# A change to a kernel

A Trainium2 kernel in raw Bass. Each change is traced through the code before it is run; then its result is given, and at the end why.

## The inputs

From the reference program:

~~~python
D_MODEL = 1024
BATCH = 1
SEQ = 1024
DEPTH = 1
DEC_BATCH = 8
DEC_SEQ = 4
PAST_LEN = 2048
PAGE_SIZE = 128
N_META = 16
RET_HEADS = 4
RET_DK = 128
RET_DV = 128
RET_CHUNK = 128
MLA_HEADS = 4
Q_LORA = 384
KV_LORA = 256
QK_NOPE = 128
QK_ROPE = 64
V_DIM = 128
D_FF = 2816
CONV_W = 3
ATTN_BLOCK = 128
ROPE_THETA = 10000.0
EPS = 1e-6
RET_W = RET_HEADS * RET_DV
MLA_W = MLA_HEADS * V_DIM
MIX_W = RET_W + MLA_W
SOFTMAX_SCALE = (QK_NOPE + QK_ROPE) ** -0.5
IN_WIDTHS = (RET_HEADS * RET_DK, RET_HEADS * RET_DK, RET_W, RET_W, Q_LORA, KV_LORA, QK_ROPE)
IN_W = sum(IN_WIDTHS)
IN_SPLITS = tuple(int(s) for s in np.cumsum(IN_WIDTHS)[:-1])
kernel_name = 'hybrid_retention_mla_convffn_step'
_drawn_inputs = setup_inputs
def setup_inputs(seed: int = 0) -> dict:
    key = jax.random.key(seed)
    ks = jax.random.split(key, 24)
    n_pages = PAST_LEN // PAGE_SIZE
    n_used = DEC_BATCH * n_pages
    n_pool = n_used + n_used // 4
    def nrm(k, shape, scale=1.0):
        return jax.random.normal(k, shape, jnp.float32) * scale
    page_table = jax.random.permutation(ks[6], n_pool)[:n_used].reshape(DEC_BATCH, n_pages).astype(jnp.int32)
    return {
        'x_prompt': nrm(ks[0], (BATCH, SEQ, D_MODEL)),
        'x_sample': nrm(ks[1], (DEC_BATCH, DEC_SEQ, D_MODEL)),
        'cache_kv_latent': nrm(ks[2], (DEPTH, n_pool, PAGE_SIZE, KV_LORA)),
        'cache_k_rope': nrm(ks[3], (DEPTH, n_pool, PAGE_SIZE, QK_ROPE)),
        'state_retention': nrm(ks[4], (DEPTH, DEC_BATCH, RET_HEADS, RET_DK, RET_DV), 0.3),
        'state_ffn_conv': nrm(ks[5], (DEPTH, DEC_BATCH, CONV_W - 1, 2 * D_FF)),
        'page_table': page_table,
        'meta_tokens': nrm(ks[7], (N_META, D_MODEL)),
        'g_mix': 1.0 + nrm(ks[8], (DEPTH, D_MODEL), 0.01),
        'w_in': nrm(ks[9], (DEPTH, D_MODEL, IN_W), D_MODEL ** -0.5),
        'g_q': 1.0 + nrm(ks[10], (DEPTH, Q_LORA), 0.01),
        'w_uq': nrm(ks[11], (DEPTH, Q_LORA, MLA_HEADS * (QK_NOPE + QK_ROPE)), Q_LORA ** -0.5),
        'g_kv': 1.0 + nrm(ks[12], (DEPTH, KV_LORA), 0.01),
        'w_uk': nrm(ks[13], (DEPTH, KV_LORA, MLA_HEADS, QK_NOPE), KV_LORA ** -0.5),
        'w_uv': nrm(ks[14], (DEPTH, KV_LORA, MLA_HEADS, V_DIM), KV_LORA ** -0.5),
        'w_out': nrm(ks[15], (DEPTH, MIX_W, D_MODEL), MIX_W ** -0.5),
        'g_ffn': 1.0 + nrm(ks[16], (DEPTH, D_MODEL), 0.01),
        'w_up': nrm(ks[17], (DEPTH, D_MODEL, 2 * D_FF), D_MODEL ** -0.5),
        'conv_w': nrm(ks[18], (DEPTH, CONV_W, 2 * D_FF), CONV_W ** -0.5),
        'conv_b': nrm(ks[19], (DEPTH, 2 * D_FF), 0.01),
        'w_down': nrm(ks[20], (DEPTH, D_FF, D_MODEL), D_FF ** -0.5),
        'g_final': 1.0 + nrm(ks[21], (D_MODEL,), 0.01),
    }
def setup_inputs(seed=0):
    import zlib
    import numpy as np
    out = dict(_drawn_inputs(seed))
    spreads = {}
    factors = {'cache_k_rope': 4.216,
     'g_mix': 3.979,
     'g_q': 8.0,
     'g_kv': 5.921,
     'g_ffn': 5.739,
     'conv_b': 8.0,
     'g_final': 5.492}
    for name, (base, spread) in spreads.items():
        noise = np.random.default_rng([zlib.crc32(name.encode()), seed]).standard_normal(out[name].shape)
        drawn = base * np.exp(spread * noise) if base else spread * noise
        out[name] = __import__('jax').numpy.asarray(drawn.astype(out[name].dtype))
    for name, factor in factors.items():
        out[name] = (out[name] * factor).astype(out[name].dtype)
    return out
~~~

## The kernel

This version passes the check below. Parts that the changes do not touch are left out, as marked.

~~~python
from contextlib import ExitStack, contextmanager
import numpy as np
import concourse.bass as bass
from concourse import mybir
F32 = mybir.dt.float32
F32R = mybir.dt.float32r
I32 = mybir.dt.int32
# ... lines 8 to 13 stand in the diff
DEC_B, DEC_T, META, SEQ = 8, 4, 16, 1024
NS = DEC_B * DEC_T
T0 = NS + META
TOK = T0 + SEQ
PROMPT0 = NS
TP = META + SEQ
NT = 1 + SEQ // P
H, DK = 4, 128
QL, KVL, RO = 384, 256, 64
QK = DK + RO
F = 2816
NF = F // P
PAST, PAGE = 2048, 128
NPAGE = PAST // PAGE
EPS = 1e-6
SCALE = float(QK) ** -0.5
GAMMA = [1.0 - 2.0 ** (-5 - h) for h in range(H)]
SCRATCH = {}
MASKED = -1.0e30
COLS = [(0, 358), (358, 358), (716, 356)]
def col0(j):
    return 0 if j == 0 else T0 + P * (j - 1)
def rows(j):
    return T0 if j == 0 else P
class Kit:
    def __init__(self, nc, whole):
        self.nc = nc
        self.whole = whole
        self.phase_sems = None
    def sb(self, ctx, name, shape, dt=F32):
        return ctx.enter_context(self.nc.sbuf_tensor("s_" + name, list(shape), dt))
    def ps(self, ctx, name, banks):
        return ctx.enter_context(self.nc.psum_tensor("p_" + name, [P, banks, 512], F32))
    def sem(self, name):
        if self.phase_sems is None:
            return self.whole.enter_context(self.nc.semaphore(name))
        handle = self.nc.alloc_semaphore(name=name)
        self.phase_sems.append(handle)
        return handle
    @contextmanager
    def phase(self):
# ... lines 55 to 59 left out
        for n in nums:
            if spans and spans[-1][1] == n:
                spans[-1][1] = n + 1
            else:
                spans.append([n, n + 1])
# ... lines 65 to 71 left out
def split_product(pe, out, hi_w, lo_w, hi_x, lo_x, first, last):
    pe.matmul(out, hi_w, hi_x, start=first, stop=False)
    pe.matmul(out, hi_w, lo_x, start=False, stop=False)
    return pe.matmul(out, lo_w, hi_x, start=False, stop=last)
def store_rows(eng, j, sample_dst, prompt_dst, src, sem):
    n = 0
    if j == 0:
        eng.dma_start(sample_dst[0:NS, :], src[0:NS]).then_inc(sem, 16)
        eng.dma_start(prompt_dst[0:META, :], src[NS:T0]).then_inc(sem, 16)
        n = 2
    else:
        r = META + P * (j - 1)
# ... lines 84 to 86 left out
class NormTurn:
# ... lines 88 to 101 left out
    def bank(self, j, b):
# ... lines 103 to 135 left out
    def hi(self, act, j):
        n, c0 = rows(j), col0(j)
        for b in range(2):
            act.wait_ge(self.turned, 2 * j + b + 1)
            act.activation(self.xh[:, 4 * b:4 * b + 4, c0:c0 + n], self.bank(j, b), ACT.Copy).then_inc(self.hi_out, 1)
    def lo(self, dve, j):
        n, c0 = rows(j), col0(j)
        for b in range(2):
            dve.wait_ge(self.hi_out, 2 * j + b + 1)
            dve.tensor_tensor(self.xl[:, 4 * b:4 * b + 4, c0:c0 + n], self.bank(j, b),
# ... lines 146 to 150 left out
def input_projection(kit, x, t, load_x, ident, xh, xl, gkv_row, gq_row, spill, outs):
    nc = kit.nc
    with ExitStack() as c:
# ... lines 154 to 202 left out
        for i in range(total):
            g, j = divmod(i, NT)
            slot_issued[i % 3] += (5 if j == 0 else 3) if GROUPS[g][0] == "kv" else 1
            issued.append(slot_issued[i % 3])
# ... lines 207 to 215 left out
        with nc.Block() as block:
            @block.sync
            def _(sp):
# ... lines 219 to 230 left out
                for i in range(total):
# ... lines 232 to 242 left out
                    n, c0 = rows(j), col0(j)
# ... lines 244 to 323 left out
            def _(dve):
                def rotate(i, z, heads, d, tab, a, b):
                    n = z.shape[0]
                    half = d // 2
                    cos = tab[0:n, 0, :].unsqueeze(1).to_broadcast([n, heads, d])
                    dve.tensor_tensor(a, z, cos, ALU.mult)
                    for to, of in ((0, half), (half, 0)):
                        sin = tab[0:n, 1, to:to + half].unsqueeze(1).to_broadcast([n, heads, half])
                        m = dve.tensor_tensor(b[:, :, to:to + half], z[:, :, of:of + half], sin, ALU.mult)
# ... lines 333 to 375 left out
            def _(pe):
# ... lines 377 to 379 left out
                for i in range(total):
# ... lines 381 to 389 left out
                    c0 = col0(j)
# ... lines 391 to 398 left out
def retention(kit, t, spill, state_in, state_out_p, state_out_s, ident, mh, ml):
    nc = kit.nc
    NZ = 4
    with ExitStack() as c:
# ... lines 403 to 420 left out
        score_b = kit.ps(c, "rt_score", 1)
# ... lines 422 to 426 left out
        S = {n: kit.sem("rt_" + n) for n in (
            "tables", "old", "eps_set", "turned", "q_out", "k_out", "scored", "kept", "out_done", "state_done",
            "summed", "rooted", "inverted", "scaled", "gated", "back", "hi_out", "lo_out", "state_set",
# ... lines 430 to 434 left out
        with nc.Block() as block:
            @block.sync
            def _(sp):
                def load(j):
                    for i, nm in enumerate(names):
                        sp.dma_start(zt[0:rows(j), j % NZ, i, :], spill[nm][col0(j):col0(j) + rows(j), :]
# ... lines 441 to 470 left out
            def _(act):
# ... lines 472 to 491 left out
                def hi_part(j):
                    n, c0 = rows(j), col0(j)
# ... lines 494 to 505 left out
            def _(dve):
                dve.wait_ge(S["tables"], 32)
                def k_part(j):
                    dve.wait_ge(S["turned"], 2 * j + 2)
                    if j >= 2:
                        dve.wait_ge(S["scored"], j - 1)
                    n = rows(j)
                    dve.tensor_copy(kf[:, j % 2, :, 0:n], heads(turn_b[:, 1, :])[:, :, 0:n]).then_inc(S["k_out"], 1)
                def keep_part(j):
                    n = rows(j)
                    dve.wait_ge(S["scored"], j + 1)
                    if j >= 2:
                        dve.wait_ge(S["out_done"], j - 1)
                    dve.tensor_tensor(pt[0:n, j % 2, :, 0:n], heads(score_b[0:n, 0, :])[:, :, 0:n],
# ... lines 520 to 532 left out
                def gate_part(j):
# ... lines 534 to 539 left out
                    dve.tensor_tensor(og[0:n, j % 2], heads(out_b[0:n, j % 2, :]),
                                      rs[0:n, j, :].unsqueeze(2).to_broadcast([n, H, DK]), ALU.mult
                                      ).then_inc(S["scaled"], 1)
                    dve.wait_ge(S["scaled"], j + 1)
                    dve.tensor_tensor(og[0:n, j % 2], og[0:n, j % 2], heads(zt[0:n, j % NZ, 3, :]), ALU.mult
                                      ).then_inc(S["gated"], 1)
                def lo_part(j):
                    n, c0 = rows(j), col0(j)
# ... lines 548 to 581 left out
            def _(pe):
# ... lines 583 to 603 left out
                for j in range(NT):
# ... lines 605 to 609 left out
                    for h in range(H):
                        m = pe.matmul(score_b[0:n, 0, h * P:h * P + n], kf[:, j % 2, h, 0:n], qf[:, j % 2, h, 0:n],
                                      start=True, stop=True)
                    m.then_inc(S["scored"], 1)
# ... lines 614 to 624 left out
                    if j >= 2:
                        pe.wait_ge(S["scaled"], j - 1)
# ... lines 627 to 629 left out
                    for h in range(H):
                        hd = slice(h * DK, (h + 1) * DK)
                        pe.matmul(out_b[0:n, j % 2, hd], pt[0:n, j % 2, h, 0:n], zt[0:n, j % NZ, 2, hd],
                                  start=True, stop=False, skip_group_check=True)
                        if j:
                            m = pe.matmul(out_b[0:n, j % 2, hd], qf[:, j % 2, h, 0:n], state[:, j % 2, h, :],
                                          start=False, stop=True, skip_group_check=True)
                        else:
                            for b in range(DEC_B):
                                m = pe.matmul(out_b[0:NS, j % 2, hd], q_own[:, h, b, :], s_old[:, b, h, :],
                                              start=False, stop=b == DEC_B - 1, skip_group_check=True)
# ... lines 641 to 653 left out
def latent_projections(kit, t, spill, x, ident, w_uv, w_uk, kn, vt, qn, qp, kp):
    nc = kit.nc
    NZ = 4
    with ExitStack() as c:
# ... lines 658 to 667 left out
        S = {n: kit.sem("lp_" + n) for n in (
            "w_uv", "w_uq", "w_uk", "rope", "turned", "turn_a", "turn_b", "proj", "proj_out", "pe_ready", "rotated", "added",
            "rturned", "r_out")}
        loaded = [kit.sem(f"lp_loaded{i}") for i in range(NZ)]
        items = [("v", j, None) for j in range(NT)]
        items += [("k", h, p) for h in range(H) for p in COLS] + [("q", h, p) for h in range(H) for p in COLS]
        with nc.Block() as block:
            @block.sync
            def _(sp):
                for j in range(NT):
# ... lines 678 to 688 left out
                    r = slice(col0(j), col0(j) + rows(j))
# ... lines 690 to 695 left out
            def _(act):
                def turn_out(j):
                    n, c0 = rows(j), col0(j)
# ... lines 699 to 702 left out
                for i, (kind, a, cols) in enumerate(items):
# ... lines 704 to 709 left out
                    else:
                        to = (kn if kind == "k" else qn)[:, a, cols[0]:cols[0] + cols[1]]
                        act.activation(to, proj_b[:, i % 3, 0:cols[1]], ACT.Copy).then_inc(S["proj_out"], 1)
            @block.vector
            def _(dve):
                def turn_out(j):
                    n, c0 = rows(j), col0(j)
                    dve.wait_ge(S["turned"], 2 * j + 2)
                    dve.tensor_copy(zf[:, 4, c0:c0 + n], turn_b[:, 1, 0:n])
                    dve.tensor_copy(kp[:, c0:c0 + n], turn_b[:, 1, P:P + n]).then_inc(S["turn_b"], 1)
                turn_out(0)
                dve.wait_ge(S["rope"], 16)
                def out_part(j):
                    n, c0 = rows(j), col0(j)
                    dve.wait_ge(S["rturned"], j + 1)
                    dve.tensor_copy(qp[:, :, c0:c0 + n], rturn_b[:, 0, 0:256].rearrange("p (a d) -> p a d", a=2)[:, :, 0:n]
                                    ).then_inc(S["r_out"], 1)
                for j in range(NT):
# ... lines 728 to 732 left out
                    half = RO // 2
# ... lines 734 to 736 left out
                    for to, of in ((0, half), (half, 0)):
                        m = dve.tensor_tensor(t2[0:n, s, :, to:to + half], z[:, :, of:of + half],
                                              rope[0:n, j, 1, to:to + half].unsqueeze(1).to_broadcast([n, H, half]),
# ... lines 740 to 747 left out
            def _(pe):
                def turn(j):
                    n = rows(j)
                    pe.wait_ge(loaded[j % NZ], 48 * (j // NZ + 1))
                    for b, blocks in enumerate(((0, 1, 2, 3), (4, 5))):
                        if j:
                            pe.wait_ge(S["turn_b"] if b else S["turn_a"], j)
                        for i, k in enumerate(blocks):
# ... lines 756 to 758 left out
                def rope_part(j):
                    n, c0 = rows(j), col0(j)
# ... lines 761 to 764 left out
                        m = pe.matmul(rope_b[0:n, j % 2, 0:H * RO], zf[:, k, c0:c0 + n], w_uq[:, k, :, DK:QK],
                                      start=k == 0, stop=k == 2)
                    m.then_inc(S["pe_ready"], 1)
                def rturn_part(j):
                    n = rows(j)
                    pe.wait_ge(S["added"], j + 1)
                    if j:
                        pe.wait_ge(S["r_out"], j)
                    for a in range(2):
                        m = pe.transpose(rturn_b[:, 0, a * P:a * P + n],
                                         t1[0:n, j % 2, 2 * a:2 * a + 2, :].rearrange("p h d -> p (h d)"),
                                         ident[0:n, 0:n])
                    m.then_inc(S["rturned"], 1)
                for i, (kind, a, cols) in enumerate(items):
                    if i + 1 < NT:
                        turn(i + 1)
                    if i < NT:
                        pe.wait_ge(S["turn_a"], i + 1)
                        pe.wait_ge(S["turn_b"], i + 1)
                    if i >= 3:
                        pe.wait_ge(S["proj_out"], i - 2)
                    if kind == "v":
                        n, c0 = rows(a), col0(a)
                        pe.wait_ge(S["w_uv"], 16)
                        for k in range(2):
                            m = pe.matmul(proj_b[0:n, i % 3, :], zf[:, 3 + k, c0:c0 + n],
                                          w_uv[:, k].rearrange("p h n -> p (h n)"), start=k == 0, stop=k == 1)
                    else:
                        pe.wait_ge(S["w_uk"], 16)
                        w, ks = (w_uk, (3, 4)) if kind == "k" else (w_uq, (0, 1, 2))
                        for k, zk in enumerate(ks):
                            m = pe.matmul(proj_b[:, i % 3, 0:cols[1]], w[:, k, a, 0:DK],
                                          zf[:, zk, cols[0]:cols[0] + cols[1]], start=k == 0, stop=k == len(ks) - 1)
                    m.then_inc(S["proj"], 1)
                    if i < NT:
                        rope_part(i)
                    if 1 <= i <= NT:
                        rturn_part(i - 1)
def prompt_attention(kit, t, ident, kn, vt, qn, qp, kp, mh, ml, qn_s, qp_s, pages):
    nc = kit.nc
    items = [(j, h) for j in range(NT) for h in range(H)]
# ... lines 806 to 811 stand in the diff
        sm = kit.sb(c, "pa_sm", [P, len(items), 4])
        score_b = kit.ps(c, "pa_score", 4)
        extra_b = kit.ps(c, "pa_extra", 1)
        out_b = kit.ps(c, "pa_out", 1)
        turn_b = kit.ps(c, "pa_turn", 2)
# ... lines 817 to 822 stand in the diff
        turns = []
        for i in range(len(items)):
            nb = geometry(i)[2]
            turns += [(i, b, min(b + 4, nb)) for b in range(0, nb, 4)]
        last_turn = {i: n for n, (i, _, _) in enumerate(turns)}
# ... lines 828 to 847 stand in the diff
            def _(pool):
                pool.memset(pr[:, :, 0:NS], 0.0).then_inc(S["zero"], 1)
                pool.tensor_copy(qn_s[:], qn[:, :, 0:NS])
                pool.tensor_copy(qp_s[:], qp[:, :, 0:NS])
                pool.wait_ge(pages.table, 16)
                for page in range(SEGP):
                    pages.load_pool(pool, 0, page)
            def copy_turn(n, eng):
                i, b0, b1 = turns[n]
                nq = geometry(i)[1]
                eng.wait_ge(S["turned"], n + 1)
                if i >= 2:
                    eng.wait_ge(S["out_done"], i - 1)
                runs = []
                if b0 == 0:
                    runs.append((0, 1, T0))
                    b0 = 1
                if b1 > b0:
                    runs.append((b0, b1, P))
                for x0, x1, nk in runs:
                    off = (x0 % 4) * P
                    src = turn_b[0:nk, n % 2, off:off + (x1 - x0) * P].rearrange("p (b q) -> p b q", q=P)[:, :, 0:nq]
                    dst = pt[0:nk, i % 2, x0:x1, 0:nq]
                    if n % 2 == 0:
                        m = nc.scalar.activation(dst, src, ACT.Copy)
                    else:
                        m = nc.vector.tensor_copy(dst, src)
                m.then_inc(S["act_out"] if n % 2 == 0 else S["dve_out"], 1)
            @block.scalar
            def _(act):
                def exp_part(i):
                    nq = geometry(i)[1]
# ... lines 880 to 887 stand in the diff
                    h, (q0, nq, _) = items[i][1], geometry(i)
                    act.wait_ge(S["out_done"], i + 1)
                    act.activation(mh[:, H + h, q0:q0 + nq], out_b[:, 0, 0:nq], ACT.Copy
                                   ).then_inc(S["hi_out"], 1)
                exp_part(0)
                for i in range(len(items)):
                    if i + 1 < len(items):
                        exp_part(i + 1)
                    for n in range(first_turn[i], last_turn[i] + 1):
                        if n % 2 == 0:
                            copy_turn(n, act)
                    if i:
                        hi_part(i - 1)
                hi_part(len(items) - 1)
            @block.vector
            def _(dve):
                dve.wait_ge(S["causal"], 16)
                dve.wait_ge(S["meta"], H)
                dve.tensor_copy(meta_s[:], extra_b[:, 0, 0:H * META].rearrange("p (h m) -> p h m", h=H)
                                ).then_inc(S["meta_out"], 1)
                dve.wait_ge(S["meta_out"], 1)
                def max_part(i):
                    j, nq = items[i][0], geometry(i)[1]
# ... lines 911 to 921 stand in the diff
                    if len(parts) == 2:
                        most = mx[0:nq, i, 2:3]
                        dve.tensor_tensor(most, mx[0:nq, i, 0:1], mx[0:nq, i, 1:2], ALU.max).then_inc(S["max_b"], 1)
                        dve.wait_ge(S["max_b"], i + 1 - H * (NT - 1))
                    dve.tensor_scalar(mx[0:nq, i, 3:4], most, -SCALE, None, ALU.mult).then_inc(S["max_c"], 1)
                def scale_part(i):
                    j, nq = items[i][0], geometry(i)[1]
                    dve.wait_ge(S["exped"], i + 1)
                    total = sm[0:nq, i, 0:1]
                    if j == NT - 1:
                        total = sm[0:nq, i, 2:3]
                        dve.tensor_tensor(total, sm[0:nq, i, 0:1], sm[0:nq, i, 1:2], ALU.add).then_inc(S["sum_a"], 1)
                        dve.wait_ge(S["sum_a"], i + 1 - H * (NT - 1))
                    dve.reciprocal(sm[0:nq, i, 3:4], total).then_inc(S["sum_b"], 1)
                    dve.wait_ge(S["sum_b"], i + 1)
                    p = pr[0:nq, i % 2, NS:T0 + P * j]
                    dve.tensor_scalar(p, p, sm[0:nq, i, 3:4], None, ALU.mult).then_inc(S["scaled"], 1)
                def lo_part(i):
                    h, (q0, nq, _) = items[i][1], geometry(i)
                    dve.wait_ge(S["hi_out"], i + 1)
                    dve.tensor_tensor(ml[:, H + h, q0:q0 + nq], out_b[:, 0, 0:nq],
                                      mh[:, H + h, q0:q0 + nq].bitcast(F32), ALU.subtract).then_inc(S["lo_out"], 1)
                max_part(0)
                for i in range(len(items)):
                    scale_part(i)
                    if i + 1 < len(items):
                        max_part(i + 1)
                    for n in range(first_turn[i], last_turn[i] + 1):
                        if n % 2:
                            copy_turn(n, dve)
                    if i:
                        lo_part(i - 1)
                lo_part(len(items) - 1)
            @block.tensor
            def _(pe):
                pe.wait_ge(S["zero"], 1)
                def meta_part():
                    q = slice(col0(NT - 1), col0(NT - 1) + P)
                    for h in range(H):
                        half = 64 * (h % 2)
                        out = extra_b[:, 0, h * META:(h + 1) * META]
                        if h:
                            pe.wait_ge(S["meta"], h)
                        pe.matmul(out, qn[:, h, q], kn[:, h, NS:T0], start=True, stop=False, skip_group_check=True)
                        m = pe.matmul(out, qp[half:half + 64, h // 2, q], kp[half:half + 64, NS:T0],
                                      start=False, stop=True, skip_group_check=True)
                        m.then_inc(S["meta"], 1)
                def score_part(i):
                    (j, h), (q0, nq, _) = items[i], geometry(i)
# ... lines 971 to 983 stand in the diff
                    pe.wait_ge(S["scaled"], i + 1)
                    for n in range(first_turn[i], last_turn[i] + 1):
                        _, b0, b1 = turns[n]
                        if n >= 2:
                            turn_out(pe, n - 2)
                        for b in range(b0, b1):
                            k0, nk = (0, T0) if b == 0 else (col0(b), P)
                            m = pe.transpose(turn_b[0:nk, n % 2, (b - b0) * P:(b - b0) * P + nq],
                                             pr[0:nq, i % 2, k0:k0 + nk], ident[0:nq, 0:nq])
                        m.then_inc(S["turned"], 1)
                def value_part(i):
                    h, (_, nq, nb) = items[i][1], geometry(i)
                    for n in range(first_turn[i], last_turn[i] + 1):
                        turn_out(pe, n)
                    if i:
                        pe.wait_ge(S["lo_out"], i)
                    for b in range(nb):
                        nk = T0 if b == 0 else P
                        m = pe.matmul(out_b[:, 0, 0:nq], vt[0:nk, b, h * DK:(h + 1) * DK], pt[0:nk, i % 2, b, 0:nq],
                                      start=b == 0, stop=b == nb - 1, skip_group_check=True)
                    m.then_inc(S["out_done"], 1)
                meta_part()
                score_part(0)
                for i in range(len(items)):
                    if i + 1 < len(items):
                        score_part(i + 1)
                    if i:
                        value_part(i - 1)
                    turn_part(i)
                value_part(len(items) - 1)
GB = 4
QR = 32
SP_B = 2
SEGP = 8
HALVES = NPAGE // SEGP
UP2 = 2
UNITS = SEGP // UP2
SEGS = (DEC_B // GB) * HALVES
SLOT_KV, SLOT_PE = SEGP * GB * KVL, SEGP * GB * RO
SEG_W = SLOT_KV + SLOT_PE
UNIT_W = 2 * (KVL // P + 1) * GB * UP2 * PAGE
class Pages:
    def __init__(self, kit, x, page_sb, slots):
        self.kit, self.x, self.page_sb = kit, x, page_sb
        self.kv = [s[:, 0:SLOT_KV].rearrange("p (g b c) -> p g b c", g=SEGP, b=GB) for s in slots]
        self.pe = [s[:, SLOT_KV:SEG_W].rearrange("p (g b c) -> p g b c", g=SEGP, b=GB) for s in slots]
# ... lines 1030 to 1035 left out
    def load(self, eng, s, p, batches, issuer):
        latents, ropes = self.x["cache_kv_latent"], self.x["cache_k_rope"]
        g, half = divmod(s, HALVES)
        for b in batches:
            at = (GB * g + b) * NPAGE + half * SEGP + p
            page = eng.value_load(self.page_sb[0:1, at:at + 1], min_val=0, max_val=latents.shape[1] - 1)
            for cache, dst in ((latents, self.kv), (ropes, self.pe)):
                eng.dma_start(dst[s % 2][:, p, b, :], cache[0, bass.ds(page, 1)].rearrange("a k c -> (a k) c")
                              ).then_inc(self.unit_in[issuer][s % 2][p // UP2], 16)
    def load_sync(self, sp, s, p):
        self.load(sp, s, p, range(SP_B), "sync")
# ... lines 1047 to 1051 left out
def decode_attention(kit, t, x, spill, ident, pages, keys_turned, w_uk, w_uv, qn_s, qp_s, mh, ml):
    nc = kit.nc
    UC_ = UP2 * PAGE
    with ExitStack() as c:
# ... lines 1056 to 1064 left out
        pr = kit.sb(c, "da_p", [P, SEGP * PAGE + DEC_T])
        pt = kit.sb(c, "da_pt", [P, SEGP + 1, P])
        mx = kit.sb(c, "da_mx", [P, SEGS, 5])
# ... lines 1068 to 1071 left out
        score_b = kit.ps(c, "da_score", 4)
        turn_b = kit.ps(c, "da_turn", 3)
        misc_b = kit.ps(c, "da_misc", 1)
        S = {n: kit.sem("da_" + n) for n in (
            "odd", "own", "own_v", "zero", "wt", "wt_out", "ql", "ql_out", "of", "of_out", "qpe_out",
            "filled", "left_act", "left_dve", "scored", "masked", "max_a", "max_b", "max_c", "max_d", "exped",
            "sum_a", "sum_b", "sum_c", "out_done", "taken", "normed", "oturned", "o_out", "uv", "hi_out", "lo_out")}
        fills = []
        place = {}
        for s in range(SEGS + 1):
            for u in range(UNITS):
# ... lines 1083 to 1085 left out
                if u == 1 and s:
                    place["probs", s - 1] = len(fills)
                    fills += [("probs", s - 1, b) for b in range(0, SEGP, 4)]
                    if (s - 1) % HALVES == HALVES - 1:
                        fills += [("probs", s - 1, SEGP)]
# ... lines 1091 to 1100 left out
        def scores_of(s):
            return score_b[:, 2 * (s % 2):2 * (s % 2) + 2, :].rearrange("p b n -> p (b n)")
        def empty(eng, n, copy):
            kind, s = fills[n][0:2]
            bank = n % 3
            eng.wait_ge(S["filled"], n + 1)
            if kind == "unit":
                _, _, u, cc, b = fills[n]
                q = s * UNITS + u
                if q >= 2:
                    eng.wait_ge(S["scored"], q - 1)
                w = P if cc < 2 else RO
                m = copy(uf[0:w, q % 2, cc, b * UC_:(b + 2) * UC_], turn_b[0:w, bank, :])
            else:
                b = fills[n][2]
                if s:
                    eng.wait_ge(S["out_done"], s * SEGP)
                if b == SEGP:
                    m = copy(pt[0:DEC_T, SEGP, :], turn_b[0:DEC_T, bank, 0:P])
                else:
                    m = copy(pt[:, b:b + 4, :], turn_b[:, bank, :].rearrange("p (b q) -> p b q", b=4))
# ... lines 1122 to 1124 left out
        with nc.Block() as block:
            @block.sync
            def _(sp):
                sp.dma_start(own_t[:], spill["kv"][0:NS, :]).then_inc(S["own"], 16)
                sp.dma_start(own_mask[:], t["own"]).then_inc(S["own"], 16)
# ... lines 1130 to 1134 left out
                for s in range(1, SEGS):
                    for p in range(SEGP):
                        if s >= 2:
                            sp.wait_ge(S["out_done"], (s - 2) * SEGP + p + 1)
                        pages.load_sync(sp, s, p)
                    if has_own(s - 1):
                        sp.wait_ge(S["out_done"], s * SEGP)
                        own_values(s // HALVES)
            @block.gpsimd
            def _(pool):
                pool.memset(qlat[:], 0.0).then_inc(S["zero"], 1)
                pool.memset(qpe[:], 0.0).then_inc(S["zero"], 1)
                pool.wait_ge(S["odd"], 16)
                pool.wait_ge(S["zero"], 2)
# ... lines 1149 to 1153 left out
                for s in range(1, SEGS):
                    for p in range(SEGP):
                        if s >= 2:
                            pool.wait_ge(S["out_done"], (s - 2) * SEGP + p + 1)
                        pages.load_pool(pool, s, p)
            @block.scalar
            def _(act):
# ... lines 1161 to 1166 left out
                def exp_part(s):
# ... lines 1168 to 1170 left out
                    act.activation(pr[:, 0:SEGP * PAGE], scores_of(s), ACT.Exp, bias=mx[:, s, 4:5], scale=SCALE,
                                   accum_out=sm[:, s, 0:1])
                    if has_own(s):
                        act.activation(sm[:, s, 2:3], mx[:, s - 1, 3:4], ACT.Exp, bias=mx[:, s, 4:5], scale=SCALE)
                        act.activation(pr[:, SEGP * PAGE:], misc_b[:, 0, 0:DEC_T], ACT.Exp, bias=mx[:, s, 4:5],
                                       scale=SCALE, accum_out=sm[:, s, 1:2]).then_inc(S["exped"], 1)
                    else:
                        act.activation(sm[:, s, 1:2], mx[:, s, 3:4], ACT.Copy, scale=0.0).then_inc(S["exped"], 1)
# ... lines 1179 to 1200 left out
            def _(dve):
# ... lines 1202 to 1204 left out
                dve.wait_ge(S["zero"], 2)
# ... lines 1206 to 1214 left out
                dve.wait_ge(S["own"], 32)
                def max_part(s):
                    dve.wait_ge(S["scored"], (s + 1) * UNITS)
                    if has_own(s):
                        own = misc_b[:, 0, 0:DEC_T]
                        dve.tensor_tensor(own, own, own_mask[:], ALU.add).then_inc(S["masked"], 1)
                        dve.reduce_max(mx[:, s, 0:1], scores_of(s), AX_X)
                        dve.wait_ge(S["masked"], s // HALVES + 1)
                        dve.reduce_max(mx[:, s, 1:2], own, AX_X).then_inc(S["max_a"], 1)
                        dve.wait_ge(S["max_a"], s // HALVES + 1)
                        dve.tensor_tensor(mx[:, s, 2:3], mx[:, s, 0:1], mx[:, s, 1:2], ALU.max
                                          ).then_inc(S["max_b"], 1)
                        dve.wait_ge(S["max_b"], s // HALVES + 1)
                        dve.tensor_tensor(mx[:, s, 3:4], mx[:, s, 2:3], mx[:, s - 1, 3:4], ALU.max
                                          ).then_inc(S["max_c"], 1)
                    else:
                        dve.reduce_max(mx[:, s, 3:4], scores_of(s), AX_X).then_inc(S["max_c"], 1)
                    dve.wait_ge(S["max_c"], s + 1)
                    dve.tensor_scalar(mx[:, s, 4:5], mx[:, s, 3:4], -SCALE, None, ALU.mult).then_inc(S["max_d"], 1)
                def sum_part(s):
                    g = s // HALVES
                    dve.wait_ge(S["exped"], s + 1)
                    dve.tensor_tensor(sm[:, s, 3:4], sm[:, s, 0:1], sm[:, s, 1:2], ALU.add).then_inc(S["sum_a"], 1)
                    dve.wait_ge(S["sum_a"], g + 1)
                    dve.scalar_tensor_tensor(out=sm[:, s, 4:5], in0=sm[:, s - 1, 0:1], scalar=sm[:, s, 2:3],
                                             in1=sm[:, s, 3:4], op0=ALU.mult, op1=ALU.add).then_inc(S["sum_b"], 1)
                    dve.wait_ge(S["sum_b"], g + 1)
                    dve.reciprocal(sm[:, s, 5:6], sm[:, s, 4:5]).then_inc(S["sum_c"], 1)
                def take_part(s):
                    g = s // HALVES
                    dve.wait_ge(S["out_done"], (s + 1) * SEGP)
# ... lines 1246 to 1291 left out
            def _(pe):
# ... lines 1293 to 1298 left out
                pe.wait_ge(S["own"], 32)
# ... lines 1300 to 1310 left out
                def fill(n):
                    kind, s = fills[n][0:2]
                    bank = n % 3
# ... lines 1314 to 1317 left out
                    if kind == "unit":
                        _, _, u, cc, b = fills[n]
                        src = pages.kv[s % 2] if cc < 2 else pages.pe[s % 2]
                        w = P if cc < 2 else RO
                        c0 = P if cc == 1 else 0
                        for i in range(4):
                            m = pe.transpose(turn_b[0:w, bank, i * P:(i + 1) * P],
                                             src[:, u * UP2 + i % UP2, b + i // UP2, c0:c0 + w], ident[:])
                    else:
                        b = fills[n][2]
                        if b == SEGP:
                            m = pe.transpose(turn_b[0:DEC_T, bank, 0:P], pr[:, SEGP * PAGE:], ident[:])
                        else:
                            for i in range(4):
                                m = pe.transpose(turn_b[:, bank, i * P:(i + 1) * P],
                                                 pr[:, (b + i) * P:(b + i + 1) * P], ident[:])
                    m.then_inc(S["filled"], 1)
                def turn(s, u):
                    pages.wait_unit(pe, s, u)
                    for n in span("unit", s, u):
                        fill(n)
                def scored_cols(out_of, keys_of, g):
                    for cc in range(3):
                        for b in range(GB):
                            w = qlat[:, cc, GB * g + b, :] if cc < 2 else qpe[:, GB * g + b, :]
                            m = pe.matmul(out_of(b), w, keys_of(cc, b), start=cc == 0, stop=cc == 2,
                                          skip_group_check=True, tile_position=(0, QR * b))
                    return m
                def score(s, u):
                    q, g = s * UNITS + u, s // HALVES
                    last = span("unit", s, u)
                    wait_left(pe, last[-1])
                    wait_left(pe, last[-2])
                    if s >= 2 and u == 0:
                        pe.wait_ge(S["exped"], s - 1)
                    m = scored_cols(
                        lambda b: score_b[QR * b:QR * (b + 1), 2 * (s % 2) + u * UC_ // 512,
# ... lines 1355 to 1362 left out
                    m.then_inc(S["scored"], 1)
                def weigh(s):
# ... lines 1365 to 1370 left out
                    if has_own(s):
                        pe.wait_ge(S["own_v"], 16 * (g + 1))
                        for b in range(GB):
                            pe.matmul(misc_b[QR * b:QR * (b + 1), 0, 0:KVL], pt[0:DEC_T, SEGP, QR * b:QR * (b + 1)],
                                      own_b[:, b, :], start=True, stop=False, skip_group_check=True,
                                      tile_position=(0, QR * b))
                    for p in range(SEGP):
                        for b in range(GB):
                            m = pe.matmul(misc_b[QR * b:QR * (b + 1), 0, 0:KVL], pt[:, p, QR * b:QR * (b + 1)],
                                          pages.kv[s % 2][:, p, b, :], start=p == 0 and not has_own(s),
                                          stop=p == SEGP - 1, skip_group_check=True, tile_position=(0, QR * b))
# ... lines 1382 to 1397 left out
                for s in range(SEGS + 1):
                    for u in range(UNITS):
# ... lines 1400 to 1405 left out
                        if u == 1 and s:
                            pe.wait_ge(S["exped"], s)
# ... lines 1408 to 1413 left out
def output_projection(kit, x, xs, xp, mh, ml, h_all, ident, par):
    nc = kit.nc
    with ExitStack() as c:
# ... lines 1417 to 1434 left out
        for i in range(total):
            at[i % 3] += 32 if i % NT == 0 else 16
            need.append(at[i % 3])
# ... lines 1438 to 1443 left out
        with nc.Block() as block:
            @block.sync
            def _(sp):
# ... lines 1447 to 1450 left out
                for i in range(total):
# ... lines 1452 to 1463 left out
                    if j == 0:
                        sp.dma_start(xt[0:NS, i % 3, :], xs[:, cols]).then_inc(loaded[i % 3], 16)
                        sp.dma_start(xt[NS:T0, i % 3, :], x["meta_tokens"][:, cols]).then_inc(loaded[i % 3], 16)
# ... lines 1467 to 1516 left out
            def _(pe):
# ... lines 1518 to 1525 left out
                for i in range(total):
                    g, j = divmod(i, NT)
                    c0 = col0(j)
# ... lines 1529 to 1547 left out
def conv_ffn(kit, x, y, ident, xh, xl, h_all, par, ys, yp):
# ... lines 1549 to 1552 left out
    with ExitStack() as c:
# ... lines 1554 to 1556 left out
        with ExitStack() as c2:
# ... lines 1558 to 1573 left out
            S = {n: kit.sem("ff_" + n) for n in (
                "wa", "wg", "wd", "hi_a", "hi_g", "hi_d", "lo_a", "lo_g", "lo_d", "zero", "up_a", "up_g",
# ... lines 1576 to 1585 left out
            with nc.Block() as block:
                @block.sync
                def _(sp):
# ... lines 1589 to 1614 left out
                    for n, buf in enumerate(state_rows):
# ... lines 1616 to 1623 left out
                def _(pool):
# ... lines 1625 to 1649 left out
                    def pair(n, last):
# ... lines 1651 to 1656 left out
                        for i in range(2):
                            keep(n * 2 + 1, i)
                            if not last:
                                lo_part(n * 2 + 2, i)
                        if not last:
                            params(n * 2 + 2, 0, 0)
                            params(n * 2 + 2, 0, 1)
                    pool.memset(u[:, :, UW:UP], 0.0).then_inc(S["zero"], 1)
                    pool.memset(eps[:], EPS).then_inc(S["zero"], 1)
# ... lines 1666 to 1673 left out
                def _(act):
# ... lines 1675 to 1683 left out
                    def u_part(n, i):
# ... lines 1685 to 1687 left out
                        for q, (c0, w) in enumerate(COLS):
                            act.wait_ge(S["up_" + kd], n * 3 + q + 1)
                            bank = up_b[:, 3 * i + q, 0:w]
                            if q == 0:
                                act.activation(u[:, i, 0:UW].rearrange("p (b r) -> p b r", b=DEC_B)[:, :, 2:],
                                               bank[:, 0:NS].rearrange("p (b r) -> p b r", b=DEC_B), ACT.Copy)
                                mm = act.activation(u[:, i, UP:UP + w - NS], bank[:, NS:], ACT.Copy)
                            else:
                                mm = act.activation(u[:, i, UP + c0 - NS:UP + c0 - NS + w], bank, ACT.Copy)
# ... lines 1697 to 1705 left out
                    def pair(n, last):
# ... lines 1707 to 1712 left out
                        for i in range(2):
                            u_part(n * 2 + 1, i)
                            if not last:
# ... lines 1716 to 1718 left out
                    act.wait_ge(S["zero"], 2)
# ... lines 1720 to 1750 left out
                def _(dve):
# ... lines 1752 to 1766 left out
                    def add_tile(n, q):
                        j, half = divmod(q, 2)
                        r = rows(j)
                        dve.wait_ge(S["down"], n * ND + q + 1)
                        part = h_all[0:r, j, half * 512:(half + 1) * 512]
# ... lines 1772 to 1813 left out
                def _(pe):
                    def up(n, i):
# ... lines 1816 to 1818 left out
                        for q, (c0, w) in enumerate(COLS):
# ... lines 1820 to 1824 left out
                    def down(n):
                        pe.wait_ge(S["lo_d"], n + 1)
                        pe.wait_ge(S["act_lo"], n * 2 + 2)
                        for q in range(ND):
                            j, half = divmod(q, 2)
                            c0, ws = col0(j), slice(half * 512, (half + 1) * 512)
# ... lines 1831 to 1861 left out
def layer(nc, x, t, y):
# ... lines 1863 to 1873 left out
    with ExitStack() as c:
        kit = Kit(nc, c)
# ... lines 1876 to 1879 left out
        def load_x(sp, xt, j, sem):
            if j == 0:
                sp.dma_start(xt[0:NS, 0, :], xs).then_inc(sem, 16)
                sp.dma_start(xt[NS:T0, 0, :], x["meta_tokens"]).then_inc(sem, 16)
# ... lines 1884 to 1887 left out
        with ExitStack() as c1:
# ... lines 1889 to 1895 left out
            with ExitStack() as c2:
# ... lines 1897 to 1905 left out
                qp = view(2 * TOK).rearrange("p (a t) -> p a t", a=2)
                kp = view(TOK)
                with kit.phase():
                    latent_projections(kit, t, spill, x, ident, w_uv, w_uk, kn, vt, qn, qp, kp)
                page_sb = kit.sb(c2, "page_table", [1, DEC_B * NPAGE], I32)
                seg0 = kit.sb(c2, "pages0", [P, SEG_W])
                pages = Pages(kit, x, page_sb, [seg0, wide[:, 0:SEG_W]])
                with kit.phase():
                    prompt_attention(kit, t, ident, kn, vt, qn, qp, kp, mh, ml, qn_s, qp_s, pages)
                with kit.phase():
                    decode_attention(kit, t, x, spill, ident, pages, wide[:, SEG_W:SEG_W + UNIT_W], w_uk, w_uv,
# ... lines 1917 to 1924 left out
def tables():
# ... lines 1926 to 1932 left out
    for i in range(META):
        pos[0, NS + i], step[0, NS + i], left[0, NS + i] = i, i, META - 1 - i
    for j in range(1, NT):
        pos[j] = META + P * (j - 1) + np.arange(P)
    step[1], left[1] = np.arange(P), P - 1 - np.arange(P)
    def rope(d):
# ... lines 1939 to 1941 left out
        both = np.stack([np.concatenate([cos, cos], -1), np.concatenate([-sin, sin], -1)], 2)
        return np.ascontiguousarray(both.transpose(1, 0, 2, 3)).astype(np.float32)
    g = np.array(GAMMA)
    decay = np.zeros((P, 2, 2, H))
    for kind in range(2):
        n = T0 if kind == 0 else P
# ... lines 1948 to 1953 left out
    chunk[:NS], chunk[NS:T0] = np.arange(NS) // DEC_T, DEC_B
    for h in range(H):
        keep[:, h, :] = np.where(l >= m, g[h] ** -float(P), 0.0)
        same = (chunk[:, None] == chunk[None, :]) & (chunk[:, None] >= 0) & (l >= m)
        length = np.where(chunk[:, None] == DEC_B, META, DEC_T)
        keep0[:, h, :] = np.where(same, g[h] ** -length.astype(float), 0.0)
    causal = np.where(m >= l, 0.0, MASKED)
    own = np.zeros((P, DEC_T))
    own[:] = 0.0
    for r in range(P):
        i = r % DEC_T
        own[r] = np.where(np.arange(DEC_T) <= i, 0.0, MASKED)
    batch_of = (np.arange(NS)[:, None] // DEC_T == np.arange(DEC_B)[None, :]).astype(np.float32)
    out = {"ident": np.eye(P), "rope_ret": rope(DK), "rope_pe": rope(RO), "decay": decay,
           "keep": np.stack([keep0, keep], 1), "causal": causal, "own": own, "batch_of": batch_of}
    return {n: np.ascontiguousarray(v, dtype=np.float32) for n, v in out.items()}
# ... lines 1970 to 1977 left out
def kernel(**inputs):
# ... lines 1979 to 1982 left out
    arrays.update({"t_" + n: v for n, v in tables().items()})
    aps = {n: nc.dram_tensor("in_" + n, a.shape, mybir.dt.from_np(a.dtype), kind="ExternalInput").ap()
           for n, a in arrays.items()}
    outs = {n: nc.dram_tensor("out_" + n, s, F32, kind="ExternalOutput").ap() for n, s in _OUTS}
    layer(nc, {n: a for n, a in aps.items() if n[:2] != "t_"}, {n[2:]: a for n, a in aps.items() if n[:2] == "t_"}, outs)
    r = _run(nc, [{"in_" + n: a for n, a in arrays.items()}], core_ids=[0])
    return tuple(r.results[0]["out_" + n] for n, _ in _OUTS)
~~~

## The check

Each version is built for the chip and then run in the instruction-level simulator with its race detector on. The run must end, and the outputs must be finite and agree with the reference within bounds. A version can fail by a data race, a semaphore race, a deadlock, NaN or inf, wrong values, a read of memory that it has not written, or a refusal by the build. The simulator fills memory that was never written with NaN and refuses most reads of bytes that still belong to an earlier tile.

## Change 1, to the kernel above

~~~diff
--- before.py
+++ after.py
@@ -8,6 +8,7 @@
 ALU = mybir.AluOpType
 ACT = mybir.ActivationFunctionType
 AX_X = mybir.AxisListType.X
+AX_XY = mybir.AxisListType.XY
 P = 128
 D = 1024
 KD = D // P
@@ -806,6 +807,7 @@
     with ExitStack() as c:
         causal = kit.sb(c, "pa_causal", [P, P])
         meta_s = kit.sb(c, "pa_meta", [P, H, META])
+        q_sw = kit.sb(c, "pa_q_sw", [P, 2, 2, P])
         pr = kit.sb(c, "pa_p", [P, 2, T0 + SEQ])
         pt = kit.sb(c, "pa_pt", [P, 2, NT, P])
         mx = kit.sb(c, "pa_mx", [P, len(items), 4])
@@ -817,6 +819,7 @@
         S = {n: kit.sem("pa_" + n) for n in (
             "causal", "zero", "meta", "meta_out", "scored", "masked", "max_a", "max_b", "max_c", "exped", "sum_a", "sum_b", "scaled",
             "turned", "act_out", "dve_out", "out_done", "hi_out", "lo_out")}
+        swapped = [kit.sem(f"pa_swapped{i}") for i in range(2)]
         def geometry(i):
             j, h = items[i]
             return (NS, META, 1) if j == 0 else (col0(j), P, j + 1)
@@ -828,20 +831,39 @@
         first_turn = {i: n for n, (i, _, _) in reversed(list(enumerate(turns)))}
         def turn_out(eng, n):
             eng.wait_ge(S["act_out"] if n % 2 == 0 else S["dve_out"], n // 2 + 1)
+        def pieces(i):
+            j, nq = items[i][0], geometry(i)[1]
+            bank = [score_b[0:nq, 2 * (i % 2) + b, :] for b in range(2)]
+            if j < 2:
+                return [(bank[0][:, 0:META + P * j], NS, META + P * j)]
+            k0, n = (T0, P * j) if j == NT - 1 else (NS, META + P * j)
+            return [(bank[b][:, 0:n // 2], k0 + b * (n // 2), n // 2) for b in range(2)]
         def scores(i):
-            j, nq = items[i][0], geometry(i)[1]
-            two = score_b[0:nq, 2 * (i % 2):2 * (i % 2) + 2, :].rearrange("p b n -> p (b n)")
-            if j < NT - 1:
-                return [(two[:, 0:META + P * j], NS, META + P * j)]
-            return [(two[:, 0:P * j], T0, P * j), (meta_s[0:nq, items[i][1], :], NS, META)]
+            (j, h), nq = items[i], geometry(i)[1]
+            parts = pieces(i)
+            k0, n = parts[0][1], sum(p[2] for p in parts)
+            to = pr[0:nq, i % 2, k0:k0 + n]
+            if len(parts) == 1:
+                return [(parts[0][0], to)]
+            both = score_b[0:nq, 2 * (i % 2):2 * (i % 2) + 2, 0:n // 2]
+            out = [(both, to.rearrange("p (b n) -> p b n", b=2))]
+            if j == NT - 1:
+                out.append((meta_s[0:nq, h, :], pr[0:nq, i % 2, NS:T0]))
+            return out
         with nc.Block() as block:
             @block.sync
             def _(sp):
                 sp.dma_start(causal[:], t["causal"]).then_inc(S["causal"], 16)
                 pages.load_table(sp)
                 sp.wait_ge(pages.table, 16)
-                for page in range(SEGP):
-                    pages.load_sync(sp, 0, page)
+                for j in range(2, NT):
+                    if j >= 4:
+                        sp.wait_ge(S["scored"], H * (j - 1))
+                    for a in (0, 64):
+                        sp.dma_start(q_sw[64 - a:128 - a, j % 2], qp[a:a + 64, :, col0(j):col0(j) + P]
+                                     ).then_inc(swapped[j % 2], 16)
+                    pages.load_sync(sp, 0, j - 2)
+                pages.load_sync(sp, 0, SEGP - 1)
                 for u in range(UNITS):
                     pages.wait_unit(sp, 0, u)
             @block.gpsimd
@@ -880,8 +902,8 @@
                     act.wait_ge(S["max_c"], i + 1)
                     if i >= 2:
                         act.wait_ge(S["turned"], last_turn[i - 2] + 1)
-                    for n, (region, k0, nk) in enumerate(scores(i)):
-                        m = act.activation(pr[0:nq, i % 2, k0:k0 + nk], region, ACT.Exp,
+                    for n, (region, to) in enumerate(scores(i)):
+                        m = act.activation(to, region, ACT.Exp,
                                            bias=mx[0:nq, i, 3:4], scale=SCALE, accum_out=sm[0:nq, i, n:n + 1])
                     m.then_inc(S["exped"], 1)
                 def hi_part(i):
@@ -911,11 +933,12 @@
                     dve.wait_ge(S["scored"], i + 1)
                     parts = scores(i)
                     w = META if j == 0 else P
-                    own = parts[0][0][:, parts[0][2] - w:]
+                    last = pieces(i)[-1]
+                    own = last[0][:, last[2] - w:]
                     dve.tensor_tensor(own, own, causal[0:nq, 0:w], ALU.add).then_inc(S["masked"], 1)
                     dve.wait_ge(S["masked"], i + 1)
-                    for n, (region, _, _) in enumerate(parts):
-                        m = dve.reduce_max(mx[0:nq, i, n:n + 1], region, AX_X)
+                    for n, (region, _) in enumerate(parts):
+                        m = dve.reduce_max(mx[0:nq, i, n:n + 1], region, AX_X if len(region.shape) == 2 else AX_XY)
                     m.then_inc(S["max_a"], 1)
                     dve.wait_ge(S["max_a"], i + 1)
                     most = mx[0:nq, i, 0:1]
@@ -971,13 +994,19 @@
                     half = 64 * (h % 2)
                     if i >= 2:
                         pe.wait_ge(S["exped"], i - 1)
-                    region, k0, n = scores(i)[0]
-                    pieces = [(region[:, a:min(a + 512, n)], k0 + a, min(512, n - a)) for a in range(0, n, 512)]
-                    for out, k0, nk in pieces:
+                    if h == 0 and j >= 2:
+                        pe.wait_ge(swapped[j % 2], 32 * (j // 2))
+                    parts = pieces(i)
+                    for out, k0, nk in parts:
                         pe.matmul(out, qn[:, h, q0:q0 + nq], kn[:, h, k0:k0 + nk], start=True, stop=False,
                                   skip_group_check=True)
-                        m = pe.matmul(out, qp[half:half + 64, h // 2, q0:q0 + nq], kp[half:half + 64, k0:k0 + nk],
-                                      start=False, stop=True, skip_group_check=True)
+                    for b, (out, k0, nk) in enumerate(parts):
+                        w = qp[half:half + 64, h // 2, q0:q0 + nq]
+                        if b:
+                            half = 64 - half
+                            w = q_sw[half:half + 64, j % 2, h // 2, :]
+                        m = pe.matmul(out, w, kp[half:half + 64, k0:k0 + nk], start=False, stop=True,
+                                      skip_group_check=True)
                     m.then_inc(S["scored"], 1)
                 def turn_part(i):
                     nq = geometry(i)[1]
~~~

### Trace

1. The hunks in order.
 - `AX_XY` names a second axis list.
 - `q_sw` is a new SBUF tile [128, 2, 2, 128] fp32, 2048 bytes per partition.
 - `swapped[0]` and `swapped[1]` are new semaphores.
 - `pieces(i)` gives one or two (PSUM slice, first key, count) tuples. `scores(i)` now gives (PSUM region, `pr` destination).
 - The sync block interleaves two SBUF-to-SBUF copies per `j` with the page loads and waits on `scored`.
 - `exp_part` writes to `to`. `max_part` masks the last piece and reduces over XY for a 3-D region.
 - `score_part` issues all 128-row products first and then the 64-row rope products, the second from `q_sw`.

2. Shapes of `pieces`.
 - j=0: nq=16, 16 columns in one bank from key 32. j=1: 144 columns, one bank.
 - j=2: n=16+256=272, two halves of 136, starting at keys 32 and 168.
 - j=5: n=656, halves of 328.
 - j=7: n=912, halves of 456.
 - j=8: k0=48, n=1024, halves of 512, which is exactly one bank.
 - Every n is even, and no piece passes 512 fp32. Each matmul writes one bank, as the Trainium skill's PSUM page requires. Items alternate between banks 0,1 and 2,3.

3. Do the probabilities land at the right keys? For j=2..7, `to` is `pr[..., 32:32+n]`, split as (b n) with b=2. Row b of the region is bank b, whose first key is `k0 + b * (n // 2)`, so the split agrees. For j=8 it is 48 to 1072, with the meta keys written to `pr[..., NS:T0]`. Together with the memset of columns 0 to 31, every column that `turn_part` transposes is still written, and `scale_part` covers NS to T0+128j as before.

4. Does the causal mask stay within one piece? It needs the last 128 keys. The smallest split half is 136 at j=2, so `own` is columns 8:136 of bank 1; at j=8 it is 384:512. At j=1 it is 16:144 and at j=0 0:16. The old masking of the last columns is kept, and the `masked` wait still stands before the reduction.

5. The reductions: `both` is [nq, 2, n//2], reduced by `AX_XY` into [nq, 1], one maximum per query row over both banks. `len(region.shape)` is 2 for one-piece items and for `meta_s`, so X is taken there. Exp has input and output of the same 3-D shape and a [nq, 1] accumulator, which adds along the free dimensions. There are two entries only at j=8, so the code that joins `mx` columns 0 and 1 and `sm` columns 0 and 1 still matches. Columns beyond n//2, which may be unwritten, are not read.

6. The swap. For a=0, `q_sw[64:128]` takes `qp[0:64]`; for a=64, `q_sw[0:64]` takes `qp[64:128]`. Both sides are [64, 2, 128]. Head h lies in `qp` at partitions 64*(h%2), plane h//2, so its swapped copy is at 64-half, same plane, which is what `half = 64 - half` and `q_sw[half:half + 64, j % 2, h // 2, :]` read. Does `kp` hold the same key values in both halves? The old code used either half of `kp` for each parity of head over one shared rope key, so both halves carry it. Operands start together at 0 or 64, a legal row tile.

7. The semaphores of the swap.
 - Buffer 0 is filled for j=2,4,6,8 with totals 32, 64, 96, 128; PE waits `32 * (j // 2)` = 32, 64, 96, 128.
 - Buffer 1 is filled for j=3,5,7 with 32, 64, 96; the waits are 32, 64, 96.
 - Can a later fill help meet an earlier wait? The j=4 fill waits `scored` >= 12, that is items 0 to 11, all of j=2. PE passed its wait for 32 before item 8. The j=5 fill waits 16, j=8 waits 28, each the end of j-2. A partial count of two copies cannot reach the whole total.
 - The same waits order the overwrite of `q_sw` after its last read. Only h=0 waits; later heads follow on the same queue.

8. Deadlock? j=2 and j=3 are loaded without a `scored` wait. PE scores items 0 to 11 from those, which releases j=4, and so on; the j=8 fill needs 28, items of j=0..6, whose fills were issued earlier. The page loads between them gate on nothing beyond the table. Pages loaded are j-2 = 0..6, then 7: eight, as before, ahead of the final `wait_unit` loop.

9. Source `qp` is written in the previous phase and only read here. The lines of `phase` that close it are left out. The last copies complete before PE passes 128 in this phase, so a later reuse of `wide` cannot overtake them.

10. PE order within an item: 128-row into bank A, 128-row into bank B, 64-row into A, 64-row into B from the other row tile. Could the last two collide, since different row tiles must not write one bank at once? They write different banks. Each bank has its own `start=True`, so one group's clear does not touch the other's bits. `scored` sits on the last matmul only; the Trainium skill's TensorE page says matmuls complete in program order, row tiles included, so it covers bank A as well. For one-piece items the order is the old one. Reuse of the pair still waits `exped` i-1.

11. Types and names. `q_sw` is fp32; the definition of `view` is left out, but slices of `wide` also receive the fp32 cache by sync DMA, so no cast is indicated. `pieces` is no longer a local of `score_part`, so the call reaches the function. The space total cannot be formed; the growth is 2 KiB.

12. No fault was found. The riskiest new access is the refill of `q_sw` under PE reads, closed by `sp.wait_ge(S["scored"], H * (j - 1))` together with the `swapped` wait. The remaining doubt is SBUF space and the unseen `view`. The forecast is a pass.

Verdict before the run: it passes the check (chance of passing: 88 in 100).

### Result

The version passed the check.

## Why change 1 passed

A near version failed with a semaphore race:

~~~text
SemaphoreRace: PE (I-5558) waits for semaphore $199 pa_swapped >= 32, which can be met by SP (I-3986) (incremented it to 16), SP (I-3987) (incremented it to 32) and also by SP (I-4026) (incremented it to 48), SP (I-4027) (incremented it to 64): on hardware the wait may pass after either.
~~~

From that version to this one:

~~~diff
--- before.py
+++ after.py
@@ -818,6 +818,7 @@
         turn_b = kit.ps(c, "pa_turn", 2)
         S = {n: kit.sem("pa_" + n) for n in (
-            "causal", "zero", "swapped", "meta", "meta_out", "scored", "masked", "max_a", "max_b", "max_c", "exped", "sum_a", "sum_b", "scaled",
+            "causal", "zero", "meta", "meta_out", "scored", "masked", "max_a", "max_b", "max_c", "exped", "sum_a", "sum_b", "scaled",
             "turned", "act_out", "dve_out", "out_done", "hi_out", "lo_out")}
+        swapped = [kit.sem(f"pa_swapped{i}") for i in range(2)]
         def geometry(i):
             j, h = items[i]
@@ -861,5 +862,5 @@
                     for a in (0, 64):
                         sp.dma_start(q_sw[64 - a:128 - a, j % 2], qp[a:a + 64, :, col0(j):col0(j) + P]
-                                     ).then_inc(S["swapped"], 16)
+                                     ).then_inc(swapped[j % 2], 16)
                     pages.load_sync(sp, 0, j - 2)
                 pages.load_sync(sp, 0, SEGP - 1)
@@ -995,5 +996,5 @@
                         pe.wait_ge(S["exped"], i - 1)
                     if h == 0 and j >= 2:
-                        pe.wait_ge(S["swapped"], 32 * (j - 1))
+                        pe.wait_ge(swapped[j % 2], 32 * (j // 2))
                     parts = pieces(i)
                     for out, k0, nk in parts:
~~~

The easiest place to break is the wait for the swapped queries. The fills for j=2 and j=3 are both issued before any `scored` wait, since `if j >= 4` gates only later ones, so four copies can be in flight together.

In the near version all four raise one semaphore. PE's `>= 32` can then be met by increments of the second pair, I-4026 and I-4027 (likely the j=3 fill), as well as by I-3986 and I-3987 (likely j=2). PE could multiply from a half of `q_sw` that had not landed.

Here `swapped = [kit.sem(f"pa_swapped{i}") for i in range(2)]` gives each slot its own count, and PE waits for `32 * (j // 2)` on `swapped[j % 2]`. The next fill of a slot stands behind `sp.wait_ge(S["scored"], H * (j - 1))`. For j=4 that is 12, items 0 to 11, so PE passed the 32 and finished reading that slot before another increment can arrive. At each wait the total equals everything issued on that semaphore.

The message decides the case; the Trainium skill's DMA page states the same rule, one semaphore per in-flight slot, because a later DMA's early engine completions can fill the count before the earlier DMA has fully landed. No chip run is shown.

The trace in hindsight. Step 7 decided it: it counted 32, 64, 96, 128 for one slot and 32, 64, 96 for the other, and asked whether a later fill could help meet an earlier wait. Those numbers hold on recount. Step 6 inferred from the old reads that both halves of `kp` carry the same key: the copy into `kp` from `turn_b` is printed, but the transposes that fill that part of `turn_b` are left out; step 9 on the unseen end of `phase`; step 11 on the unseen `view` and a space total that could not be formed. The pass settles the space doubt and the build's acceptance of the copies and the XY reduction, and supports the `kp` inference by value in the simulator.

To carry over. When a change adds double-buffered DMA fills, list the fills that can be in flight at each wait. If more than one slot's fill can be, check that each slot has its own semaphore, or that the wait names the total of everything issued on the one they share, and that the next fill on that semaphore is issued only after the consumer passed the previous wait, or after the increments which that wait counts have arrived.
